# A change to a kernel

A Trainium2 kernel in raw Bass. Each change is traced through the code before it is run; then its result is given, and at the end why.

## The inputs

From the reference program:

~~~python
D_MODEL = 1024
BATCH = 1
SEQ = 1024
DEPTH = 1
CHUNK = 64
CONV_DIM = 512
CONV_WIDTH = 31
SB_HEADS = 8
SB_HEAD_DIM = 64
SB_DIM = SB_HEADS * SB_HEAD_DIM
Q_BLOCK = 128
N_BRANCH = 2
PEER_HEADS = 8
PEER_KEY_DIM = 256
PEER_HALF = PEER_KEY_DIM // 2
N_KEYS = 128
N_EXPERTS = N_KEYS * N_KEYS
PEER_TOPK = 16
TOKEN_BLOCK = 128
LN_EPS = 1e-5
DEEPNORM_ALPHA = (2.0 * DEPTH) ** 0.25
DEEPNORM_BETA = (8.0 * DEPTH) ** -0.25
COL_CONV = 0
COL_Q = COL_CONV + 2 * CONV_DIM
COL_K = COL_Q + SB_DIM
COL_V = COL_K + SB_DIM
COL_GATE = COL_V + SB_DIM
IN_COLS = COL_GATE + N_BRANCH * D_MODEL
kernel_name = "hybrid_conv_stickbreak_peer_deepnorm"
_drawn_inputs = setup_inputs
def setup_inputs(seed: int = 0) -> dict:
    key = jax.random.key(seed)
    ks = jax.random.split(key, 24)
    L, D = DEPTH, D_MODEL
    f32 = jnp.float32
    nrm = lambda k, shape, s: jax.random.normal(k, shape, f32) * s
    x = jax.random.normal(ks[0], (BATCH, SEQ, D), f32)
    w_in = nrm(ks[1], (L, D, IN_COLS), D ** -0.5)
    col_scale = jnp.ones((IN_COLS,), f32).at[COL_V:COL_GATE].set(DEEPNORM_BETA)
    w_in = w_in * col_scale
    b_in = nrm(ks[2], (L, IN_COLS), 0.02)
    conv_w_dw = nrm(ks[3], (L, CONV_WIDTH, CONV_DIM), CONV_WIDTH ** -0.5)
    conv_b_dw = nrm(ks[4], (L, CONV_DIM), 0.02)
    conv_ln_g = 1.0 + nrm(ks[5], (L, CONV_DIM), 0.02)
    conv_ln_b = nrm(ks[6], (L, CONV_DIM), 0.02)
    conv_w_pw2 = nrm(ks[7], (L, CONV_DIM, D), DEEPNORM_BETA * CONV_DIM ** -0.5)
    conv_b_pw2 = nrm(ks[8], (L, D), 0.02)
    sb_w_o = nrm(ks[9], (L, SB_DIM, D), DEEPNORM_BETA * SB_DIM ** -0.5)
    w_out = nrm(ks[10], (L, D, D), DEEPNORM_BETA * D ** -0.5)
    b_out = nrm(ks[11], (L, D), 0.02)
    ln1_g = 1.0 + nrm(ks[12], (L, D), 0.02)
    ln1_b = nrm(ks[13], (L, D), 0.02)
    peer_w_q = nrm(ks[14], (L, D, PEER_HEADS * PEER_KEY_DIM), D ** -0.5)
    peer_keys_1 = nrm(ks[15], (L, PEER_HEADS, N_KEYS, PEER_HALF), PEER_HALF ** -0.5)
    peer_keys_2 = nrm(ks[16], (L, PEER_HEADS, N_KEYS, PEER_HALF), PEER_HALF ** -0.5)
    peer_u = nrm(ks[17], (L, N_EXPERTS, D), D ** -0.5)
    peer_v = nrm(ks[18], (L, N_EXPERTS, D), DEEPNORM_BETA)
    ln2_g = 1.0 + nrm(ks[19], (L, D), 0.02)
    ln2_b = nrm(ks[20], (L, D), 0.02)
    return {"x": x, "w_in": w_in, "b_in": b_in,
            "conv_w_dw": conv_w_dw, "conv_b_dw": conv_b_dw,
            "conv_ln_g": conv_ln_g, "conv_ln_b": conv_ln_b,
            "conv_w_pw2": conv_w_pw2, "conv_b_pw2": conv_b_pw2,
            "sb_w_o": sb_w_o, "w_out": w_out, "b_out": b_out,
            "ln1_g": ln1_g, "ln1_b": ln1_b,
            "peer_w_q": peer_w_q, "peer_keys_1": peer_keys_1, "peer_keys_2": peer_keys_2,
            "peer_u": peer_u, "peer_v": peer_v,
            "ln2_g": ln2_g, "ln2_b": ln2_b}
def setup_inputs(seed=0):
    import zlib
    import numpy as np
    out = dict(_drawn_inputs(seed))
    spreads = {}
    factors = {'b_in': 3.204,
     'conv_b_dw': 3.484,
     'conv_ln_g': 4.199,
     'conv_ln_b': 4.323,
     'conv_b_pw2': 2.834,
     'ln2_g': 2.836,
     'ln2_b': 2.949}
    for name, (base, spread) in spreads.items():
        noise = np.random.default_rng([zlib.crc32(name.encode()), seed]).standard_normal(out[name].shape)
        drawn = base * np.exp(spread * noise) if base else spread * noise
        out[name] = __import__('jax').numpy.asarray(drawn.astype(out[name].dtype))
    for name, factor in factors.items():
        out[name] = (out[name] * factor).astype(out[name].dtype)
    return out
~~~

## The kernel

This version passes the check below. Parts that the changes do not touch are left out, as marked.

~~~python
import math
from contextlib import ExitStack
import concourse.bass as bass
from concourse import mybir
F32 = mybir.dt.float32
F32R = mybir.dt.float32r
BF16 = mybir.dt.bfloat16
U32 = mybir.dt.uint32
ALU = mybir.AluOpType
ACT = mybir.ActivationFunctionType
AX_X = mybir.AxisListType.X
P = 128
D = 1024
S = 1024
KD = D // P
NB = S // P
HALF = 512
# ... lines 18 to 20 left out
PAD = TAPS - 1
HEADS = 8
DH = 64
PAIRS = HEADS // 2
PH = 8
NKEY = 128
TOPK = 16
NEG = -3.0e38
EPS = 1e-5
ALPHA = 2.0 ** 0.25
RING = 8
DIAGS = 4
BLK = 4
QUAD = 32
# ... lines 35 to 42 left out
class Steps:
    def __init__(self, eng, sem, base=0, started=None):
        self.eng, self.sem, self.base, self.n, self.started = eng, sem, base, 0, started
    def link(self, ins):
        ins.then_inc(self.sem, 1)
        self.n += 1
        if self.started is None:
# ... lines 50 to 55 stand in the diff
    eng.wait_ge(sem, value)
# ... lines 57 to 63 stand in the diff
PART0 = 9 * STEPS
TAPS0 = 2 * STEPS + 7
TAP_STEPS = 8 * STEPS - TAPS0, 2 * STEPS - 2
# ... lines 67 to 74 left out
STICK_STEPS = (6, 5, 5, 4)
def width(n):
    return (NB - UNITS[n][1]) * P
def stick_step(u):
    G = ATT0 + u // BLK * sum(STICK_STEPS) + sum(STICK_STEPS[:u % BLK])
# ... lines 80 to 88 left out
SLABS = ([(0, h) for h in range(PH)] + [(0, h) for h in range(ALONE)] + [(1, h) for h in range(PH)]
         + [(1, h) for h in range(ALONE_LATE)])
LATE_SLAB = PH + ALONE
# ... lines 92 to 103 left out
def slab_blocks(i):
    if slab_alone(i):
        return 0, 1
    return (1, BLK) if PH <= i < LATE_SLAB or i >= LATE_SLAB + PH else (0, BLK)
def slab_in_turn(t):
# ... lines 109 to 116 stand in the diff
            return ctx.enter_context(nc.semaphore(name))
        LOW, HIGH = 96, 205
        def overlay(name, first, last, dt):
            with ExitStack() as below:
                if first:
                    below.enter_context(nc.sbuf_tensor(name + "_below", [P, first * KB], F32))
                return below.enter_context(nc.sbuf_tensor(name, [P, (last - first) * KB], dt))
        arena_low = overlay("arena_low", 0, LOW, F32)
        arena_high = overlay("arena_high", LOW, HIGH, F32)
        x_hi_bytes = overlay("x_hi_bytes", 64, 80, F32R)
        wv_hi_bytes = overlay("wv_hi_bytes", 80, 96, F32R)
        w_bytes = overlay("w_bytes", 112, 144, F32R)
        branch_w_bytes = overlay("branch_w_bytes", 144, 160, F32R)
# ... lines 130 to 135 stand in the diff
            arena, first = (arena_low, 0) if kib < LOW else (arena_high, LOW)
            flat = arena[:, int((kib - first) * KB):int((kib - first) * KB) + n]
            if len(shape) == 1:
                return flat
            if len(shape) == 2:
                return flat.rearrange("p (a b) -> p a b", b=shape[1])
            return flat.rearrange("p (a b c) -> p a b c", b=shape[1], c=shape[2])
# ... lines 143 to 168 left out
        def split_products(out, w_pair, x_pair, first, last):
            (w_hi, w_lo), (x_hi, x_lo) = w_pair, x_pair
            nc.tensor.matmul(out, w_hi, x_hi, start=first, stop=False)
            nc.tensor.matmul(out, w_hi, x_lo, start=False, stop=False)
            return nc.tensor.matmul(out, w_lo, x_hi, start=False, stop=last)
# ... lines 174 to 186 left out
        x1 = [at(80, BLK, D), at(32, BLK, D)]
# ... lines 188 to 192 left out
        x1T = at(48, BLK, KD, P)
# ... lines 194 to 212 left out
        store = at(160, BLK - 1, PH, 2 * NKEY)
        ln2_g_bc = at(184, D)
        ln2_b_bc = at(188, D)
        pre2 = at(192, D)
# ... lines 217 to 220 left out
        live = at(200, 2 * NKEY)
        gates = at(201, BLK * PH, TOPK)
        idx_f = at(203, TOPK)
        top_v = at(203.125, 2, TOPK)
        soft = at(203.25, TOPK)
# ... lines 226 to 231 stand in the diff
        q_bias8 = small("q_bias8", [CC])
        ones_row = ctx.enter_context(nc.sbuf_tensor("ones_row", [1, P], F32))
        stats = small("stats", [2, 6])
# ... lines 235 to 243 left out
        idx_now = small("idx_now", [TOPK], U32)
        top_i = small("top_i", [2, TOPK], U32)
        pos = small("pos", [TOPK], U32)
# ... lines 247 to 252 stand in the diff
        ps = ctx.enter_context(nc.psum_tensor("ps", [P, 8, HALF], F32))
        ps_flat = ps[:, :, :].rearrange("p a b -> p (a b)")
        xT_in = [sem(f"xT_in{k}") for k in range(KD)]
        cols_in = sem("cols_in")
        w_in = [sem(f"w_in{j}") for j in range(4)]
        wv_in = sem("wv_in")
        bv_in = sem("bv_in")
        v_read = sem("v_read")
        proj_done = sem("proj_done")
        psum_read = [sem(f"psum_read{j}") for j in range(4)]
        v_done = sem("v_done")
# ... lines 264 to 277 left out
        z_done = sem("z_done")
        rest_done = sem("rest_done")
        beta_done = sem("beta_done")
        stick_zero = sem("stick_zero")
        starts_ready = sem("starts_ready")
        stick_done = sem("stick_done")
        att_done = sem("att_done")
        turned = sem("turned")
        att_kq_done = sem("att_kq_done")
        av_done = sem("av_done")
        out_read = sem("out_read")
        wgate_in = [sem(f"wgate_in{j}") for j in range(2)]
        wbranch_in = [sem(f"wbranch_in{j}") for j in range(4)]
        gates_done = sem("gates_done")
# ... lines 292 to 297 left out
        w_rounded = sem("w_rounded")
        w_split = sem("w_split")
        branch_done = sem("branch_done")
        sigs_ready = sem("sigs_ready")
        mix_step = sem("mix_step")
        mixed = sem("mixed")
        wout_in = [sem(f"wout_in{j}") for j in range(2)]
# ... lines 305 to 321 left out
        q_ready = sem("q_ready")
        score_psum = sem("score_psum")
        score_ready = sem("score_ready")
# ... lines 325 to 337 left out
        y_read = sem("y_read")
        ln2_step = sem("ln2_step")
        var2_ready = sem("var2_ready")
        std2_ready = sem("std2_ready")
        out_ready = sem("out_ready")
# ... lines 343 to 345 left out
        stored = sem("stored")
# ... lines 347 to 357 left out
        wconv_in = [sem(f"wconv_in{j}") for j in range(2)]
# ... lines 359 to 373 left out
        branch_late = sem("branch_late")
# ... lines 375 to 380 stand in the diff
        def query_bank(i):
            return 2 if i < 2 else 4
# ... lines 383 to 389 stand in the diff
            return {early: [0], early + 1: [1], late: [2], late + 1: [3, 4]}.get(G, [])
        def row_bank(n):
            return 6 if n == 4 else 4
        def row_of(pb):
            return ((pb + BLK) % NB) * P
        @block.sync
        def _(sp_eng):
            sp_eng.dma_start(w_ring[:, 0, :, :].rearrange("p a b -> p (a b)"), w_proj_d[0, :, :]).then_inc(w_in[0], 16)
            for k in range(KD):
                sp_eng.dma_start(xT[:, k, :], xT_d[:, k, 0, :]).then_inc(xT_in[k], 16)
            sp_eng.dma_start(cols[:, :], cols_d).then_inc(cols_in, 16)
            for j in range(1, 4):
                sp_eng.dma_start(w_ring[:, j, :, :].rearrange("p a b -> p (a b)"), w_proj_d[j, :, :]).then_inc(w_in[j], 16)
            sp_eng.dma_start(w_v, w_v_d).then_inc(wv_in, 16)
            sp_eng.dma_start(bv_early, bv_d.partition_broadcast(P)).then_inc(bv_in, 16)
# ... lines 405 to 413 left out
            def load_conv(c, j):
# ... lines 415 to 418 left out
                src = w_proj_d[2 * c + j, :, :].rearrange("p (a b) -> p a b", b=HALF)
# ... lines 420 to 452 left out
            def store_out(pb):
                sp_eng.wait_ge(out_ready, pb + 1)
                sp_eng.dma_start(out_d[row_of(pb):row_of(pb) + P, :], pre2).then_inc(stored, 16)
# ... lines 456 to 533 left out
            load_slab(LATE_SLAB + 1)
            load_slab(LATE_SLAB + 2)
# ... lines 536 to 548 stand in the diff
                pool.sem_inc(s, START)
            for j in range(CC):
                pool.memset(conv_in[:, j, HALF:HALF + PAD], 0.0).then_inc(pad_ready, 1)
            pool.memset(mean_w[1], 1.0 / CONV).then_inc(consts, 1)
# ... lines 553 to 558 stand in the diff
                                          pattern=[[-1, n]], channel_multiplier=1)
# ... lines 560 to 568 left out
            pool.wait_ge(v_read, BLK)
            pool.memset(starts[:, P:HALF], 0.0).then_inc(starts_ready, 1)
            pool.tensor_copy(starts[:, 0:P], ident).then_inc(starts_ready, 1)
# ... lines 572 to 586 left out
        def _(pe):
# ... lines 588 to 787 left out
            def scores(i):
# ... lines 789 to 798 left out
                for j in range(j0, j1):
                    for half in range(2):
# ... lines 801 to 805 left out
                        last = nc.tensor.matmul(out, q, keys[:, half * P:(half + 1) * P], start=True, stop=True,
                                                skip_group_check=True)
                last.then_inc(score_psum, 1)
            def experts(t, g):
# ... lines 810 to 812 left out
                pe.wait_ge(diag_ready, t * TOPK + 2 * g + 2)
                for turn in range(4):
                    s, h = 2 * g + turn // 2, turn % 2
                    cs = slice(D + h * HALF, D + (h + 1) * HALF)
                    for r in range(P // QUAD):
                        out = (r + turn) % 4 * QUAD
                        rows = slice(r * QUAD, (r + 1) * QUAD)
                        last = nc.tensor.matmul(ps[out:out + QUAD, y_bank(t // PH) + turn, :], diag[rows, s % DIAGS, :],
                                                ring[rows, s % RING, cs], start=fresh, stop=False, skip_group_check=True)
# ... lines 822 to 833 stand in the diff
                    pe.wait_ge(odd_copied, 2 * pb + (1 if turn == 1 else 2))
                    if turn == 3:
                        pe.wait_ge(merged, 2 * pb + 1)
                    for r in range(P // QUAD):
                        src = (r + turn) % 4 * QUAD
                        rows, out = slice(src, src + QUAD), slice(r * QUAD, (r + 1) * QUAD)
                        last = nc.tensor.matmul(ps[out, y + turn % 2, :], quad_eye[rows, :], part[rows, :],
                                                start=(turn == 1), stop=False, skip_group_check=True)
                    if turn == 1:
                        last.then_inc(merged, 1)
                last.then_inc(merged, 1)
# ... lines 845 to 1001 left out
            def spread(n):
                if n == 0:
                    pe.wait_ge(rows_in, 64)
                    pe.wait_ge(score_ready, PH)
# ... lines 1006 to 1012 left out
                for h in range(2):
# ... lines 1014 to 1019 stand in the diff
# ... lines 1020 to 1033 left out
            pe.wait_ge(wout_in[0], 16)
            wout_mm(0, 0, CC)
            pe.wait_ge(wout_in[1], 16)
# ... lines 1037 to 1042 left out
            queries_block(1)
# ... lines 1044 to 1052 stand in the diff
                    if t == 0 and 2 <= g < 6:
# ... lines 1054 to 1059 left out
                    select(t, g)
# ... lines 1061 to 1068 stand in the diff
                nc.scalar.activation(w1_hi_r[:, j, :, :], w_ring[:, j, :, :], ACT.Copy).then_inc(w1_rounded, 1)
            act.wait_ge(w_in[0], 16)
            round_w1(0)
            for k in range(KD):
                act.wait_ge(xT_in[k], 16)
                nc.scalar.activation(x_hi_r[:, k, :], xT[:, k, :], ACT.Copy).then_inc(x_rounded, 1)
# ... lines 1075 to 1244 left out
            def odd_out(pb):
                for s in (RING - 1, RING - 3):
                    act.wait_ge(expert_used[s], START + (pb + 1) * 2 * PH)
                if pb == 0:
                    act.wait_ge(conv_late_done, 3)
                else:
                    act.wait_ge(stored, pb * 16)
                act.wait_ge(idx_ready, START + 2 * min((pb + 1) * PH + 1, TURNS))
                y = y_bank(pb)
                nc.scalar.activation(pre2.rearrange("p (a b) -> p a b", b=HALF), ps[:, y + 1:y + 4:2, :],
                                     ACT.Copy).then_inc(odd_copied, 1)
                nc.scalar.activation(onehot_row, ps[:, y + 2, :], ACT.Copy).then_inc(odd_copied, 1)
            def finish_std(pb):
                act.wait_ge(var2_ready, pb + 1)
                nc.scalar.activation(std[:, :], mv[:, 1:2], ACT.Sqrt, bias=eps_col[:, :]).then_inc(std2_ready, 1)
# ... lines 1260 to 1320 left out
            def beside(t, g):
# ... lines 1322 to 1354 left out
                j, o = divmod(G - OUT0, 4)
                if 1 <= j <= BLK and o == 0:
# ... lines 1357 to 1362 stand in the diff
                    return
# ... lines 1364 to 1392 left out
            for half in range(2):
                hs = slice(half * NKEY, (half + 1) * NKEY)
                act.wait_ge(q_psum, half + 1)
                nc.scalar.activation(qT_block[:, half, :], ps[:, 2 + half, 0:P], ACT.Copy).then_inc(q_ready, 1)
                if half == 0:
                    act.wait_ge(turned_half, 3)
                else:
                    act.wait_ge(score_psum, 1)
                nc.scalar.activation(live[:, hs], ps[:, 4 + half, 0:NKEY],
                                     ACT.Copy).then_inc(x1T_half if half == 0 else score_ready, 1)
# ... lines 1403 to 1406 left out
            for t in range(TURNS):
# ... lines 1408 to 1414 stand in the diff
                    expert_weights(t, g, steps)
                    if t == 1 and g == 0:
                        x1T_out(1)
# ... lines 1418 to 1436 stand in the diff
            nc.vector.memset(half_col[:, :], 0.5).then_inc(eps_ready, 1)
            def split_w1(i):
                j = i % 4
                dve.wait_ge(w1_rounded, i + 1)
                nc.vector.tensor_tensor(w1_lo_r[:, j, :, :], w_ring[:, j, :, :], w1_hi_r[:, j, :, :].bitcast(F32),
                                        ALU.subtract).then_inc(w1_split, 1)
            split_w1(0)
            for k in range(KD):
                dve.wait_ge(x_rounded, k + 1)
                nc.vector.tensor_tensor(x_lo_r[:, k, :], xT[:, k, :], x_hi_r[:, k, :].bitcast(F32),
                                        ALU.subtract).then_inc(x_split, 1)
# ... lines 1448 to 1453 left out
            def conv_tap(steps, c, k):
                tap = c * TAPS + C_CW + k
                src = conv_in[:, c, PAD - k:PAD - k + HALF]
# ... lines 1457 to 1460 left out
                else:
                    ins = nc.vector.scalar_tensor_tensor(out=out, in0=src, scalar=cols[:, tap:tap + 1], in1=out,
# ... lines 1463 to 1586 left out
            def norm_stats(tile, steps, var_ready):
                for h in range(2):
                    last = nc.vector.bn_stats(stats[:, h, :], tile[:, h * HALF:(h + 1) * HALF])
                steps.link(last)
                nc.vector.bn_aggr(mv[:, :], stats[:, :, :].rearrange("p a b -> p (a b)")).then_inc(var_ready, 1)
            def norm_centre(tile, g_bc, var_ready, turn):
                dve.wait_ge(var_ready, turn + 1)
                nc.vector.scalar_tensor_tensor(out=tile, in0=tile, scalar=mv[:, 0:1], in1=g_bc, op0=ALU.subtract, op1=ALU.mult)
            def norm_rstd(steps, std_ready, turn):
                dve.wait_ge(std_ready, turn + 1)
                steps.link(nc.vector.reciprocal(rstd[:, :], std[:, :]))
            def norm_scale(out, tile, b_bc):
                return nc.vector.scalar_tensor_tensor(out=out, in0=tile, scalar=rstd[:, 0:1], in1=b_bc, op0=ALU.mult, op1=ALU.add)
# ... lines 1600 to 1615 left out
            def x1_norm(pb):
# ... lines 1617 to 1622 left out
                for half in range(2):
                    hs = slice(half * HALF, (half + 1) * HALF)
# ... lines 1625 to 1635 left out
            for m in range(KD):
                if m + 2 < KD:
                    split_branch(m + 2)
                if m == KD - 1:
# ... lines 1640 to 1645 stand in the diff
                b, h = r // PH % BLK, head_of(r)
                return live if b == 0 else store[:, b - 1, h, :]
            def topk_half(steps, r, half, k):
                s_half = score_of(r)[:, half * NKEY:(half + 1) * NKEY]
                top = top_v[:, half, 8 * k:8 * k + 8]
# ... lines 1651 to 1654 left out
            def topk_pairs(steps, r, k):
                cf = cand.rearrange("p a b -> p (a b)")
                top = top_s[:, 8 * k:8 * k + 8]
# ... lines 1658 to 1666 left out
            def expert_index(steps, r, k):
                oh = onehot.rearrange("p k (a j) -> p k a j", a=2)
# ... lines 1669 to 1707 left out
            def y_out(pb):
                c, j = pb // BLK, pb % BLK
                dve.wait_ge(merged, 2 * pb + 2)
                nc.vector.scalar_tensor_tensor(out=pre2, in0=x1[c][:, j, :], scalar=ALPHA, in1=ps_flat[:, y_bank(pb) * HALF:(y_bank(pb) + 2) * HALF],
                                               op0=ALU.mult, op1=ALU.add).then_inc(y_read, 1)
            def finish(pb, part):
                if part == 0:
                    dve.wait_ge(y_read, pb + 1)
                    norm_stats(pre2, Steps(dve, ln2_step, pb * 2), var2_ready)
                if part == 1:
# ... lines 1718 to 1729 stand in the diff
                dve.wait_ge(conv_a_psum, c + 1)
# ... lines 1731 to 1733 left out
                nc.vector.scalar_tensor_tensor(out=conv_in_late[c % 2][:, 0:HALF], in0=ps[:, 6, :], scalar=cols[:, C_A + c:C_A + c + 1],
                                               in1=conv_in_late[c % 2][:, 0:HALF], op0=ALU.add, op1=ALU.mult).then_inc(glu_late_done, 1)
                nc.vector.tensor_copy(conv_in_late[c % 2][:, HALF:HALF + PAD], pads[c]).then_inc(pads_late, 1)
                dve.wait_ge(pads_late, c + 1)
            def late_tap(i):
                c, k = divmod(i, TAPS)
                tap = C_CW + c * TAPS + k
                src, out = conv_in_late[c % 2][:, PAD - k:PAD - k + HALF], conv_h[0][:, c, :]
# ... lines 1742 to 1744 left out
                else:
                    ins = nc.vector.scalar_tensor_tensor(out=out, in0=src, scalar=cols[:, tap:tap + 1], in1=out,
# ... lines 1747 to 1846 left out
            assert steps.n == FIRST_STEPS, steps.n
# ... lines 1848 to 1858 stand in the diff
                            pick(t + 1, 4 + g, steps)
# ... lines 1860 to 1868 left out
                    if t + 1 < TURNS and g == 5:
                        softmax(t + 1)
# ... lines 1871 to 1880 stand in the diff
    import concourse.bacc as bacc
    from concourse.bass_utils import run_bass_kernel_spmd
    def arr(a):
        return np.asarray(a)[0]
# ... lines 1885 to 1897 left out
    data = {
# ... lines 1899 to 1906 left out
        "slabs": np.concatenate([
            ktile(arr(peer_w_q)).reshape(P, KD, PH, 2 * P).transpose(2, 0, 1, 3).reshape(PH, P, KD * 2 * P),
# ... lines 1909 to 1914 stand in the diff
        "b_out": arr(b_out), "ln1_g": arr(ln1_g), "ln1_b": arr(ln1_b), "ln2_g": arr(ln2_g), "ln2_b": arr(ln2_b),
    }
    nc = bacc.Bacc("TRN2", target_bir_lowering=False, num_devices=1)
    arrays, aps = {}, []
    for name, a in data.items():
        a = np.ascontiguousarray(a)
# ... lines 1921 to 1926 stand in the diff
~~~

## The check

Each version is built for the chip and then run in the instruction-level simulator with its race detector on. The run must end, and the outputs must be finite and agree with the reference within bounds. A version can fail by a data race, a semaphore race, a deadlock, NaN or inf, wrong values, a read of memory that it has not written, or a refusal by the build. The simulator fills memory that was never written with NaN and refuses most reads of bytes that still belong to an earlier tile.

## Change 1, to the kernel above

~~~diff
--- before.py
+++ after.py
@@ -50,6 +50,11 @@
             self.eng.wait_ge(self.sem, self.base + self.n)
         else:
             wait_alone(self.eng, self.sem, self.base + self.n, self.started)
+class Again:
+    def __init__(self, sem, spent):
+        self.sem, self.spent = sem, spent
+def wait_again(eng, again, value):
+    eng.wait_ge(again.sem, again.spent + value)
 def wait_alone(eng, sem, value, started):
     value = eng.to_reg(value)
     eng.wait_ge(started, 1)
@@ -57,7 +62,9 @@
 UNITS = [(p, b) for p in range(PAIRS) for b in range(BLK, NB)]
 NU = len(UNITS)
 GROUP = 4
-TURNS = NB * PH
+DENSE = 2
+GB = NB - DENSE
+TURNS = GB * PH
 STEPS = TOPK // 2
 ALONE = 3
 ALONE_LATE = 1
@@ -109,8 +116,24 @@
     if t <= LATE_SLAB - 3:
         return t + 2
     return t - 30 + LATE_SLAB if 30 <= t < 30 + PH + ALONE_LATE else None
-def build(nc, xT_d, x_d, w_proj_d, w_v_d, w_mix_d, w_out_d, slabs_d, uv_d, cols_d, bv_d,
-          b_out_d, ln1_g_d, ln1_b_d, ln2_g_d, ln2_b_d, out_d):
+U0 = 39 * 8
+U_STEPS, V_STEPS = 41, 31
+PICK0 = 32 * 8
+PICK_PARTS = 5
+NT = NKEY
+CH = 8
+GROUPS = DENSE * P // 4
+G_STEP0 = 24
+def u_first(s):
+    return NT * s // U_STEPS
+def v_first(v):
+    return NT * v // V_STEPS
+def w_step(c):
+    return U_STEPS + max(v for v in range(V_STEPS) if v_first(v) <= c * CH) - 1
+def dense_head(k):
+    return (1 + k // DENSE) % PH
+def build(nc, xT_d, x_d, w_proj_d, w_v_d, w_mix_d, w_out_d, slabs_d, uv_d, ut_d, cols_d, bv_d,
+          b_out_d, ln1_g_d, ln1_b_d, ln2_g_d, ln2_b_d, g_d, act_d, out_d):
     ctx = ExitStack()
     with ctx:
         def sem(name):
@@ -130,6 +153,8 @@
         branch_x_bytes = overlay("branch_x_bytes", 24, 56, F32R)
         w1_hi_bytes = overlay("w1_hi_bytes", 96, 112, F32R)
         x_lo_bytes = overlay("x_lo_bytes", 160, 176, F32R)
+        w_lo_bytes = overlay("w_lo_bytes", 0, 16, F32R)
+        w_hi2_bytes = overlay("w_hi2_bytes", 48, 64, F32R)
         ctx.enter_context(nc.sbuf_tensor("arenas", [P, HIGH * KB], F32))
         def at(kib, *shape):
             n = math.prod(shape)
@@ -226,6 +251,29 @@
         two_eyes = at(203.5, 2 * P)
         ident = two_eyes[:, 0:P]
         quad_eye = at(204.5, QUAD)
+        u_slot = [at(64 + 4 * i, KD, P) for i in range(8)]
+        v_raw = [at(64 + 4 * i, D) for i in range(4)]
+        v_lo_r = [x_hi_bytes[:, i * D:(i + 1) * D] for i in range(4)]
+        v_hi_r = [wv_hi_bytes[:, i * D:(i + 1) * D] for i in range(4)]
+        act_out = [at(8 * i, CH, DENSE * P) for i in range(2)]
+        act_in = [at(8 * i, CH, DENSE * P) for i in range(2)]
+        w_lo_c = [w_lo_bytes[:, i * 2 * D:(i + 1) * 2 * D].rearrange("p (a b) -> p a b", b=DENSE * P) for i in range(2)]
+        w_hi_c = [w_hi2_bytes[:, i * 2 * D:(i + 1) * 2 * D].rearrange("p (a b) -> p a b", b=DENSE * P) for i in range(2)]
+        g_in = [at(16 + 8 * i, 16, CH * 16) for i in range(2)]
+        g_out = [at(168 + 8 * i, NKEY, 16) for i in range(2)]
+        hot = at(16, 2, 4, 2 * P)
+        d_onehot = at(25, TOPK, 2 * TOPK)
+        d_cand = at(27, TOPK, TOPK)
+        picks = at(28, DENSE, 3, P)
+        picksT = at(25, DENSE, 3, P)
+        d_top_v = at(31, 2, TOPK)
+        d_top_s = at(31.125, TOPK)
+        d_soft = at(31.1875, TOPK)
+        d_den, d_rden = at(31.25, 1), at(31.2578125, 1)
+        d_top_i = at(31.3125, 2, TOPK).bitcast(U32)
+        d_pos = at(31.4375, TOPK).bitcast(U32)
+        d_pos_ab = at(31.5, TOPK, 2).bitcast(U32)
+        dense_y = [at(64 + 4 * j, D) for j in range(DENSE)]
         def small(name, shape, dt=F32):
             return ctx.enter_context(nc.sbuf_tensor(name, [P] + shape, dt))
         cols = small("cols", [N_COLS])
@@ -247,6 +295,7 @@
         pos_ab = small("pos_ab", [TOPK, 2], U32)
         iota16 = small("iota16", [TOPK])
         iota_i = small("iota_i", [TOPK], mybir.dt.int32)
+        iota128 = small("iota128", [P])
         top_s = small("top_s", [TOPK])
         den = small("den", [1])
         rden = small("rden", [1])
@@ -375,6 +424,28 @@
         mix_late_step = sem("mix_late_step")
         mixed_late = sem("mixed_late")
         rows_spread = sem("rows_spread")
+        u_in = [Again(xT_in[i], 32 if i < PAIRS else 16) for i in range(8)]
+        u_used = Again(z_done, 32)
+        act_ready = Again(rest_done, 32)
+        act_stored = [Again(wout_in[i], 16) for i in range(2)]
+        d_step = Again(beta_done, 32)
+        d_shifted = Again(stick_done, 32)
+        d_exp = Again(att_done, 32)
+        picked = Again(turned, 32)
+        picks_turned = Again(v_done, 4)
+        picks_ready = Again(v_read, 4)
+        hot_ready = Again(att_kq_done, 32)
+        g_psum = Again(av_done, 16)
+        g_read = Again(out_read, 4)
+        g_stored = [Again(wv_in, 16), Again(bv_in, 16)]
+        v_in = [Again(wbranch_in[i], 32) for i in range(4)]
+        v_rounded = Again(gates_done, 16)
+        v_lo_done = Again(sigs_ready, 16)
+        v_used = Again(branch_done, 8)
+        chunk_in = [Again(wconv_in[i], 64) for i in range(2)]
+        w_mul = Again(mix_step, 8)
+        w_high = Again(w_rounded, 24)
+        w_low = Again(w_split, 24)
         block = ctx.enter_context(nc.Block())
         TOPK_STEPS = 19
         FIRST_STEPS = 22
@@ -383,7 +454,7 @@
         def score_bank(i):
             return 5 if slab_alone(i) else 6
         def y_bank(pb):
-            return 4 if pb > BLK and pb % 2 == 1 else 0
+            return 0
         spread_rows = [ln2_g_bc, ln2_b_bc, b_out_bc[1], ln1_g_bc[1], ln1_b_bc[1]]
         def rows_at(G):
             early, late = 6 * STEPS, OUT0 - 2
@@ -536,13 +607,61 @@
             store_out(3)
             for i in range(LATE_SLAB + 3, len(SLABS)):
                 load_slab(i)
-            for pb in range(BLK, NB - 1):
-                store_out(pb)
-            for half in range(2):
-                hs = slice(half * HALF, (half + 1) * HALF)
-                sp_eng.wait_ge(out_ready, NB + half)
-                sp_eng.dma_start(out_d[row_of(NB - 1):row_of(NB - 1) + P, hs], pre2[:, hs]).then_inc(stored, 16)
-            sp_eng.wait_ge(stored, 16 * (NB + 1))
+            def load_u(n):
+                if n == 0:
+                    sp_eng.wait_ge(score_psum, len(SLABS))
+                if n >= 8:
+                    wait_again(sp_eng, u_used, n - 7)
+                sp_eng.dma_start(u_slot[n % 8].rearrange("p a b -> p (a b)"), ut_d[n, :, :]).then_inc(u_in[n % 8].sem, 16)
+            def store_act(c):
+                wait_again(sp_eng, act_ready, CH * (c + 1))
+                sp_eng.dma_start(act_d[c, :, :], act_out[c % 2].rearrange("p a b -> p (a b)")).then_inc(act_stored[c % 2].sem, 16)
+            def store_g(i):
+                wait_again(sp_eng, g_read, 4 * (i + 1))
+                sp_eng.dma_start(g_d[i, :, :], g_out[i % 2].rearrange("p a b -> p (a b)")).then_inc(g_stored[i % 2].sem, 16)
+            def load_v(n):
+                if n < 4:
+                    wait_again(sp_eng, u_used, NT - 7 + n)
+                else:
+                    wait_again(sp_eng, v_used, n - 3)
+                sp_eng.dma_start(v_raw[n % 4], uv_d[n * P:(n + 1) * P, D:2 * D]).then_inc(v_in[n % 4].sem, 16)
+            def load_chunk(c):
+                if c == 0:
+                    for i in range(2):
+                        wait_again(sp_eng, act_stored[i], 16 * NT // CH // 2)
+                        wait_again(sp_eng, g_stored[i], 16 * 16 // 2)
+                if c >= 2:
+                    wait_again(sp_eng, v_used, CH * (c - 1))
+                src = g_d[:, :, c * CH * 16:(c + 1) * CH * 16].rearrange("a p b -> p a b")
+                sp_eng.dma_start(g_in[c % 2], src).then_inc(chunk_in[c % 2].sem, 16)
+                sp_eng.dma_start(act_in[c % 2].rearrange("p a b -> p (a b)"), act_d[c, :, :]).then_inc(chunk_in[c % 2].sem, 16)
+            for n in range(NT):
+                load_u(n)
+                if n % CH == 0 and n >= 2 * CH:
+                    store_act(n // CH - 2)
+                for i in range(16):
+                    if n == u_first(G_STEP0 + i + 1) + 8:
+                        store_g(i)
+                if n == u_first(17) + 8:
+                    store_out(BLK)
+            store_act(NT // CH - 2)
+            for i in range(16):
+                if u_first(G_STEP0 + i + 1) + 8 >= NT:
+                    store_g(i)
+            for n in range(4):
+                load_v(n)
+            store_act(NT // CH - 1)
+            load_chunk(0)
+            load_chunk(1)
+            for n in range(4, NT):
+                if n % CH == 4 and CH < n < NT - CH:
+                    load_chunk(n // CH + 1)
+                load_v(n)
+            store_out(GB - 1)
+            for j in range(DENSE):
+                sp_eng.wait_ge(out_ready, GB + 1 + j)
+                sp_eng.dma_start(out_d[row_of(GB + j):row_of(GB + j) + P, :], dense_y[j]).then_inc(stored, 16)
+            sp_eng.wait_ge(stored, 16 * NB)
         @block.gpsimd
         def _(pool):
             for s in psum_read + expert_used + [idx_ready, idx_copied]:
@@ -553,6 +672,7 @@
             pool.memset(ones_row[:, :], 1.0).then_inc(consts, 1)
             pool.memset(two_eyes, 0.0).then_inc(pool_step, 1)
             pool.memset(quad_eye, 0.0).then_inc(pool_step, 1)
+            pool.iota(live[:, 0:P].bitcast(mybir.dt.int32), pattern=[[1, P]], base=0, channel_multiplier=0)
             pool.iota(iota_i[:, :], pattern=[[1, TOPK]], base=0, channel_multiplier=0).then_inc(consts, 1)
             def ones_where(tile, n, base):
                 return pool.affine_select(out=tile, in_=tile, compare_op=ALU.not_equal, fill=1.0, base=base,
@@ -822,12 +942,8 @@
                     if h == 1:
                         last.then_inc(expert_used[s % RING], 1)
             def banks_free(pb):
-                if pb <= BLK and pb >= 1:
+                if pb >= 1:
                     pe.wait_ge(y_read, pb)
-                if pb == BLK + 1:
-                    pe.wait_ge(score_ready, len(SLABS))
-                if pb > BLK + 1:
-                    pe.wait_ge(y_read, pb - 1)
             def merge(pb):
                 y = y_bank(pb)
                 for turn, part in ((1, pre2[:, 0:HALF]), (2, onehot_row), (3, pre2[:, HALF:2 * HALF])):
@@ -1014,6 +1130,62 @@
                     last = nc.tensor.matmul(ps[:, row_bank(n) + h, :], ones_row[:, :],
                                             spread_rows[n][0:1, h * HALF:(h + 1) * HALF], start=True, stop=True)
                 last.then_inc(rows_psum, 1)
+            def turn_picks():
+                pe.wait_ge(score_ready, len(SLABS))
+                wait_again(pe, picked, DENSE * PH)
+                for i in range(DENSE * 3):
+                    last = nc.tensor.transpose(ps_flat[:, 6 * HALF + i * P:6 * HALF + (i + 1) * P], picks[:, i // 3, i % 3, :], ident)
+                last.then_inc(picks_turned.sem, 1)
+            def u_tile(n):
+                if n == 0:
+                    pe.wait_ge(q_ready, 2 * len(SLABS))
+                if n >= 4:
+                    wait_again(pe, act_ready, n - 3)
+                wait_again(pe, u_in[n % 8], 16 * (n // 8 + 1))
+                o = n % 2 * 2 * P
+                for k in range(KD):
+                    last = nc.tensor.matmul(ps[:, 4 + n % 4 // 2, o:o + 2 * P], u_slot[n % 8][:, k, :],
+                                            x1T[:, BLK - DENSE:BLK, k, :], start=(k == 0), stop=(k == KD - 1),
+                                            skip_group_check=True)
+                last.then_inc(u_used.sem, 1)
+            def g_group(i):
+                wait_again(pe, hot_ready, i + 1)
+                if i == 0:
+                    wait_again(pe, picks_ready, 1)
+                if i >= 2:
+                    wait_again(pe, g_read, i - 1)
+                for q in range(4):
+                    last = nc.tensor.matmul(ps[:, 6 + i % 2, q * P:(q + 1) * P], hot[:, i % 2, q, 0:P],
+                                            hot[:, i % 2, q, P:2 * P], start=True, stop=True, skip_group_check=True)
+                last.then_inc(g_psum.sem, 1)
+            def v_tile(n):
+                if n == 0:
+                    wait_again(pe, act_ready, NT)
+                    wait_again(pe, g_read, GROUPS)
+                if n % CH == 0:
+                    wait_again(pe, w_low, n // CH + 1)
+                wait_again(pe, v_lo_done, n + 1)
+                c, i = n // CH, n % CH
+                for j in range(DENSE):
+                    js = slice(j * P, (j + 1) * P)
+                    for h in range(2):
+                        hs = slice(h * HALF, (h + 1) * HALF)
+                        last = split_products(ps[:, 4 + 2 * j + h, :], (w_hi_c[c % 2][:, i, js], w_lo_c[c % 2][:, i, js]),
+                                              (v_hi_r[n % 4][:, hs], v_lo_r[n % 4][:, hs]), n == 0, n == NT - 1)
+                last.then_inc(v_used.sem, 1)
+            def dense(s):
+                if s == G_STEP0:
+                    turn_picks()
+                if 0 <= s < U_STEPS:
+                    for n in range(u_first(s), u_first(s + 1)):
+                        u_tile(n)
+                if G_STEP0 <= s < G_STEP0 + 16:
+                    for i in range(4 * (s - G_STEP0), 4 * (s - G_STEP0) + 4):
+                        g_group(i)
+                v = s - U_STEPS
+                if 0 <= v < V_STEPS:
+                    for n in range(v_first(v), v_first(v + 1)):
+                        v_tile(n)
             def select(t, g):
                 i = slab_in_turn(t)
                 if i is None:
@@ -1044,9 +1216,7 @@
             scores(1)
             for t in range(TURNS):
                 for g in range(STEPS):
-                    if t % PH == 0 and 1 <= t // PH <= BLK and g == 0:
-                        merge(t // PH - 1)
-                    if t % PH == 0 and t // PH > BLK and g == 1:
+                    if t % PH == 0 and t >= PH and g == 0:
                         merge(t // PH - 1)
                     if t == 0 and g == 0:
                         wout_mm(2, 0, KD)
@@ -1061,8 +1231,9 @@
                     beside(t, g)
                     for n in rows_at(t * STEPS + g):
                         spread(n)
+                    dense(t * STEPS + g - U0)
                     experts(t, g)
-            merge(NB - 1)
+            merge(GB - 1)
         @block.scalar
         def _(act):
             def round_w1(j):
@@ -1357,6 +1528,52 @@
                     std1(BLK + j - 1)
                 if 1 <= j <= BLK and o == 2:
                     x1T_out(BLK + j - 1)
+            def dense_act(n):
+                c = n // CH
+                wait_again(act, u_used, n + 1)
+                if n % CH == 0 and c >= 2:
+                    wait_again(act, act_stored[c % 2], 16 * (c // 2))
+                o = n % 2 * 2 * P
+                nc.scalar.activation(act_out[c % 2][:, n % CH, :], ps[:, 4 + n % 4 // 2, o:o + 2 * P],
+                                     ACT.Gelu).then_inc(act_ready.sem, 1)
+            def g_group(i):
+                wait_again(act, g_psum, i + 1)
+                b, q = i // 4, 4 * (i % 4)
+                if i % 4 == 0 and b >= 2:
+                    wait_again(act, g_stored[b % 2], 16 * (b // 2))
+                nc.scalar.activation(g_out[b % 2][:, :, q:q + 4], ps[:, 6 + i % 2, :].rearrange("p (t a) -> p a t", a=P),
+                                     ACT.Copy).then_inc(g_read.sem, 1)
+            def round_v(n):
+                wait_again(act, v_in[n % 4], 16 * (n // 4 + 1))
+                if n < 4:
+                    wait_again(act, u_used, NT - 3 + n)
+                nc.scalar.activation(v_hi_r[n % 4], v_raw[n % 4], ACT.Copy).then_inc(v_rounded.sem, 1)
+            def dense(G):
+                k, part = divmod(G - PICK0, PICK_PARTS)
+                if 0 <= k < DENSE * PH and part == 3:
+                    wait_again(act, d_shifted, k + 1)
+                    nc.scalar.activation(d_soft, d_soft, ACT.Exp, accum_out=d_den).then_inc(d_exp.sem, 1)
+                s = G - U0
+                if s == G_STEP0:
+                    wait_again(act, picks_turned, 1)
+                    nc.scalar.activation(picksT.rearrange("p a b c -> p (a b c)"), ps_flat[:, 6 * HALF:6 * HALF + DENSE * 3 * P],
+                                         ACT.Copy).then_inc(picks_ready.sem, 1)
+                if 0 <= s < U_STEPS:
+                    for n in range(u_first(s), u_first(s + 1)):
+                        dense_act(n)
+                if G_STEP0 <= s < G_STEP0 + 16:
+                    for i in range(4 * (s - G_STEP0), 4 * (s - G_STEP0) + 4):
+                        g_group(i)
+                v = s - U_STEPS
+                if -1 <= v < V_STEPS:
+                    for n in range(v_first(v) + 2 if v >= 0 else 0, min(v_first(v + 1) + 2, NT)):
+                        round_v(n)
+                for c in range(NT // CH):
+                    if s == w_step(c):
+                        wait_again(act, w_mul, c + 1)
+                        if c == 0:
+                            wait_again(act, u_used, NT)
+                        nc.scalar.activation(w_hi_c[c % 2], act_in[c % 2], ACT.Copy).then_inc(w_high.sem, 1)
             def select(t, g):
                 i = slab_in_turn(t)
                 if i is None:
@@ -1408,7 +1625,7 @@
                 act.wait_ge(gates_ready, t + 1)
                 steps = Steps(act, gelu_step, t * TOPK)
                 for g in range(STEPS):
-                    if t % PH == 0 and 1 <= t // PH <= BLK and g == 0:
+                    if t % PH == 0 and t >= PH and g == 0:
                         odd_out(t // PH - 1)
                     if g == 4 and t + 1 < TURNS:
                         soft_exp(t + 1)
@@ -1418,19 +1635,19 @@
                         x1T_out(2)
                     if t == 1 and g == 1:
                         x1T_out(3)
-                    if t % PH == 0 and t // PH > BLK and g == 0:
-                        odd_out(t // PH - 1)
                     if t % PH == 0 and t >= 1 and g == 4:
                         finish_std(t // PH - 1)
                     select(t, g)
                     beside(t, g)
                     for n in rows_at(t * STEPS + g):
                         spread_out(n)
+                    dense(t * STEPS + g)
                     if t == 0 and g in (1, 6):
                         std1(2 + g // 4)
                 assert steps.n == TOPK
-            odd_out(NB - 1)
-            finish_std(NB - 1)
+            odd_out(GB - 1)
+            for pb in range(GB - 1, NB):
+                finish_std(pb)
         @block.vector
         def _(dve):
             nc.vector.memset(eps_col[:, :], EPS).then_inc(eps_ready, 1)
@@ -1640,6 +1857,7 @@
                     x1_residual(0)
                 mix(m)
             dve.wait_ge(consts, 6)
+            nc.vector.tensor_copy(iota128[:, :], live[:, 0:P].bitcast(mybir.dt.int32))
             nc.vector.tensor_copy(iota16[:, :], iota_i[:, :]).then_inc(iota_ready, 1)
             dve.wait_ge(iota_ready, 1)
             def score_of(r):
@@ -1718,12 +1936,95 @@
                     norm_centre(pre2, ln2_g_bc, var2_ready, pb)
                 if part == 2:
                     norm_rstd(Steps(dve, ln2_step, pb * 2 + 1), std2_ready, pb)
-                if part == 3 and pb + 1 < NB:
+                if part == 3:
                     norm_scale(pre2, pre2, ln2_b_bc).then_inc(out_ready, 1)
-                if part == 3 and pb + 1 == NB:
-                    for half in range(2):
-                        hs = slice(half * HALF, (half + 1) * HALF)
-                        norm_scale(pre2[:, hs], pre2[:, hs], ln2_b_bc[:, hs]).then_inc(out_ready, 1)
+            def dense_finish(j):
+                pb, y = GB + j, dense_y[j]
+                wait_again(dve, v_used, NT)
+                nc.vector.scalar_tensor_tensor(out=y, in0=x1[1][:, pb - BLK, :], scalar=ALPHA,
+                                               in1=ps_flat[:, (4 + 2 * j) * HALF:(6 + 2 * j) * HALF],
+                                               op0=ALU.mult, op1=ALU.add).then_inc(y_read, 1)
+                dve.wait_ge(y_read, pb + 1)
+                norm_stats(y, Steps(dve, ln2_step, pb * 2), var2_ready)
+                norm_centre(y, ln2_g_bc, var2_ready, pb)
+                norm_rstd(Steps(dve, ln2_step, pb * 2 + 1), std2_ready, pb)
+                norm_scale(y, y, ln2_b_bc).then_inc(out_ready, 1)
+            def dense_pick(k, part, steps):
+                h, j = dense_head(k), k % DENSE
+                scores = store[:, BLK - DENSE - 1 + j, h, :]
+                if part == 0:
+                    dve.wait_ge(score_ready, LATE_SLAB + h + 1 if h >= ALONE_LATE else len(SLABS))
+                if part < 2:
+                    s_half = scores[:, part * NKEY:(part + 1) * NKEY]
+                    for i in range(2):
+                        top = d_top_v[:, part, 8 * i:8 * i + 8]
+                        steps.link(nc.vector.max(top, s_half))
+                        steps.link(nc.vector.max_index(d_top_i[:, part, 8 * i:8 * i + 8], top, s_half))
+                        if i == 0:
+                            steps.link(nc.vector.match_replace(s_half, top, s_half, NEG))
+                if part == 2:
+                    cf = d_cand.rearrange("p a b -> p (a b)")
+                    steps.link(nc.vector.tensor_tensor(d_cand, d_top_v[:, 0, :].unsqueeze(2).to_broadcast([P, TOPK, TOPK]),
+                                                       d_top_v[:, 1, :].unsqueeze(1).to_broadcast([P, TOPK, TOPK]), ALU.add))
+                    for i in range(2):
+                        top = d_top_s[:, 8 * i:8 * i + 8]
+                        steps.link(nc.vector.max(top, cf))
+                        steps.link(nc.vector.max_index(d_pos[:, 8 * i:8 * i + 8], top, cf))
+                        if i == 0:
+                            steps.link(nc.vector.match_replace(cf, top, cf, NEG))
+                    nc.vector.tensor_scalar(d_soft, d_top_s, d_top_s[:, 0:1], None, ALU.subtract).then_inc(d_shifted.sem, 1)
+                if part == 3:
+                    oh = d_onehot.rearrange("p k (a j) -> p k a j", a=2)
+                    nc.vector.tensor_scalar(d_pos_ab[:, :, 0], d_pos, 4, None, ALU.logical_shift_right)
+                    steps.link(nc.vector.tensor_scalar(d_pos_ab[:, :, 1], d_pos, 15, None, ALU.bitwise_and))
+                    steps.link(nc.vector.tensor_tensor(
+                        oh, d_pos_ab.unsqueeze(3).to_broadcast([P, TOPK, 2, TOPK]),
+                        iota16[:, :].unsqueeze(1).unsqueeze(1).to_broadcast([P, TOPK, 2, TOPK]), ALU.is_equal))
+                    steps.link(nc.vector.tensor_tensor(
+                        oh, oh, d_top_i.unsqueeze(1).to_broadcast([P, TOPK, 2, TOPK]), ALU.mult))
+                    steps.link(nc.vector.tensor_reduce(picks[:, j, 0:2, h * TOPK:(h + 1) * TOPK].rearrange("p a k -> p k a"),
+                                                       oh, AX_X, ALU.add))
+                if part == 4:
+                    wait_again(dve, d_exp, k + 1)
+                    steps.link(nc.vector.reciprocal(d_rden, d_den))
+                    nc.vector.tensor_scalar(picks[:, j, 2, h * TOPK:(h + 1) * TOPK], d_soft, d_rden, None,
+                                            ALU.mult).then_inc(picked.sem, 1)
+            def hot_group(i):
+                if i == 0:
+                    wait_again(dve, picks_ready, 1)
+                if i >= 2:
+                    wait_again(dve, g_psum, i - 1)
+                j = i // (P // 4)
+                for q in range(4):
+                    t = 4 * i + q - j * P
+                    nc.vector.tensor_scalar(hot[:, i % 2, q, 0:P], iota128[:, :], picksT[:, j, 1, t:t + 1], None, ALU.is_equal)
+                    last = nc.vector.tensor_scalar(hot[:, i % 2, q, P:2 * P], iota128[:, :], picksT[:, j, 0, t:t + 1],
+                                                   picksT[:, j, 2, t:t + 1], ALU.is_equal, ALU.mult)
+                last.then_inc(hot_ready.sem, 1)
+            def dense(G):
+                k, part = divmod(G - PICK0, PICK_PARTS)
+                if 0 <= k < DENSE * PH:
+                    dense_pick(k, part, pick_steps)
+                s = G - U0
+                if G_STEP0 <= s < G_STEP0 + 16:
+                    for i in range(4 * (s - G_STEP0), 4 * (s - G_STEP0) + 4):
+                        hot_group(i)
+                now = [c for c in range(NT // CH) if s == w_step(c)]
+                for c in now:
+                    wait_again(dve, chunk_in[c % 2], 32 * (c // 2 + 1))
+                    a = act_in[c % 2].rearrange("p i (b t) -> p i b t", t=16)
+                    nc.vector.tensor_tensor(a, a, g_in[c % 2].rearrange("p b (i t) -> p i b t", t=16),
+                                            ALU.mult).then_inc(w_mul.sem, 1)
+                v = s - U_STEPS
+                if -1 <= v < V_STEPS:
+                    for n in range(v_first(v) + 2 if v >= 0 else 0, min(v_first(v + 1) + 2, NT)):
+                        wait_again(dve, v_rounded, n + 1)
+                        nc.vector.tensor_tensor(v_lo_r[n % 4], v_raw[n % 4], v_hi_r[n % 4].bitcast(F32),
+                                                ALU.subtract).then_inc(v_lo_done.sem, 1)
+                for c in now:
+                    wait_again(dve, w_high, c + 1)
+                    nc.vector.tensor_tensor(w_lo_c[c % 2], act_in[c % 2], w_hi_c[c % 2].bitcast(F32),
+                                            ALU.subtract).then_inc(w_low.sem, 1)
             def late_glu(c):
                 if c >= 2:
                     dve.wait_ge(conv_late_done, c - 1)
@@ -1848,11 +2149,12 @@
             softmax(0)
             x1_block(1)
             next_steps = Steps(dve, topk_step, FIRST_STEPS)
+            pick_steps = Steps(dve, d_step.sem, d_step.spent)
             for t in range(TURNS):
                 steps, next_steps = next_steps, Steps(dve, topk_step, FIRST_STEPS + (t + 1) * TOPK_STEPS)
                 for g in range(STEPS):
                     dots(t, g)
-                    if t % PH == 0 and t >= 1 and g == (1 if t // PH > BLK else 0):
+                    if t % PH == 0 and t >= 1 and g == 0:
                         y_out(t // PH - 1)
                     if t + 1 < TURNS and g < 4:
                         if picked_early(t + 1):
@@ -1871,10 +2173,13 @@
                     if t == 0 and g in (1, 6):
                         x1_block(2 + g // 4)
                     beside(t, g)
+                    dense(t * STEPS + g)
                 assert t + 1 == TURNS or steps.n == TOPK_STEPS
-            y_out(NB - 1)
+            y_out(GB - 1)
             for part in range(4):
-                finish(NB - 1, part)
+                finish(GB - 1, part)
+            for j in range(DENSE):
+                dense_finish(j)
 def kernel(x, w_in, b_in, conv_w_dw, conv_b_dw, conv_ln_g, conv_ln_b, conv_w_pw2, conv_b_pw2, sb_w_o,
            w_out, b_out, ln1_g, ln1_b, peer_w_q, peer_keys_1, peer_keys_2, peer_u, peer_v, ln2_g, ln2_b):
     import numpy as np
@@ -1909,6 +2214,7 @@
             np.stack([arr(peer_keys_1), arr(peer_keys_2)], axis=1).transpose(0, 3, 1, 2).reshape(PH, P, 2 * NKEY)],
             axis=2),
         "uv": np.concatenate([arr(peer_u), arr(peer_v)], axis=1),
+        "ut": arr(peer_u).reshape(NKEY, NKEY, KD, P).transpose(0, 3, 2, 1).reshape(NKEY, P, D),
         "cols": np.concatenate([col(bi[0:col_v]), col(bi[col_g:]), col(arr(conv_b_pw2)), col(arr(conv_b_dw)),
                                 col(arr(conv_ln_g)), col(arr(conv_ln_b)), taps], axis=1),
         "bv": bi[col_v:col_g].reshape(1, -1),
@@ -1921,6 +2227,8 @@
         arrays[f"{name}_dram"] = a
         aps.append(nc.dram_tensor(f"{name}_dram", a.shape, mybir.dt.from_np(a.dtype), kind="ExternalInput").ap())
     out = nc.dram_tensor("out_dram", (S, D), F32, kind="ExternalOutput").ap()
-    build(nc, *aps, out)
+    spread = nc.dram_tensor("spread_dram", (16, P, 16 * NKEY), F32).ap()
+    acts = nc.dram_tensor("acts_dram", (NT // CH, P, CH * DENSE * P), F32).ap()
+    build(nc, *aps, spread, acts, out)
     r = run_bass_kernel_spmd(nc, [arrays], core_ids=[0])
     return r.results[0]["out_dram"][::-1].reshape(1, S, D)
~~~

### Trace

1. Hunks in order.
- `Again`/`wait_again`: a wait at `spent + value` on a reused semaphore.
- `DENSE = 2`, `GB = 6`, `TURNS = 48`.
- Constants `U0 = 312`, `PICK0 = 256`, `U_STEPS, V_STEPS = 41, 31`, `NT = 128`, `CH = 8`, `GROUPS = 64`; new DRAM arguments.
- F32R overlays at 0–16 and 48–64 KiB.
- New SBUF views (`u_slot`, `v_*`, `act_*`, `g_*`, `hot`, `picks`, `picksT`, `d_*`, `dense_y`), `iota128`.
- `Again` objects over old semaphores.
- `y_bank` is always 0.
- SP: `load_u`, `store_act`, `store_g`, `load_v`, `load_chunk`, last stores.
- Pool: iota into `live`.
- PE: `banks_free`; `turn_picks` (banks 6–7), `u_tile` (4–5), `g_group` (6–7), `v_tile` (4–7); `merge` timing.
- ACT: `dense_act`, `g_group`, `round_v`, `dense`; `odd_out` timing.
- DVE: `iota128` copy, `dense_finish`, `dense_pick`, `hot_group`, `dense`.
- Host: `ut`, two DRAM scratch tensors.

2. Schedule. G runs to 48·8−1 = 383, so s = G−312 ends at 71 = 41+31−1; every U and V step runs. Picks take G = 256..335; `turn_picks` is at s = 24, G = 336, directly after. Groups take s = 24..39, 64 in all, equal to `GROUPS`.

3. Spent counts. `z_done` 32 against NU = 16 units: `STICK_STEPS` 6, 5, 5, 4 and widths 512, 384, 256, 128 give no visible factor of two, and the increments are left out. All `spent` values rest on omitted lines and are not judged.

4. PSUM banks 4–5. `o = n % 2 * 2 * P` and bank `4 + n % 4 // 2` give: n=0 bank 4 columns 0:256, n=1 bank 4 columns 256:512, n=2 bank 5 low, n=3 bank 5 high, n=4 bank 4 low. Every matmul has 128 stationary columns, so it writes all four quadrants.

`dense_act(n)` waits `wait_again(act, u_used, n + 1)` and reads tile n's half bank. `u_tile(n)` waits `act_ready, n - 3` only for n ≥ 4.

Can ACT read a bank while PE writes it? Trip s=0 holds `u_first(0)=0` to `u_first(1)=3`, so PE issues tiles 0, 1, 2 back to back. After tile 0, `u_used` is spent+1 and `dense_act(0)` may read bank 4 columns 0:256. `u_tile(1)` waits only on `u_in[1]` and writes bank 4 columns 256:512 with eight matmuls. Its DMA `load_u(1)` waits on nothing from ACT, and `dense_act(0)` waits for one increment, not two. No semaphore orders the pair in either direction.

Middle trip: n=65 waits `act_ready` ≥ 62, tiles 0..61 read, while ACT may be reading tile 64 in the same bank 4. Also n=64 waits for 61 reads (tiles 0..60); tile 61 sits in bank 4's high half and may still be under ACT's read. Last trip: n=127 waits for 124 reads and shares bank 5 with tile 126.

The Trainium skill, "PSUM — Partial Sum Buffer", states that two engines on one bank × quadrant collide whether they touch the same bytes or disjoint columns, and that the guard must be by bank, not by address. The byte ranges are guarded (n−3 covers tile n−4); the bank is not. This is a bank conflict on these pairs of tiles.

5. Does `start=(k == 0)` harm the neighbour half? The same page says the first matmul clears the written-bits of the bank, not its data. Matmuls finish in program order per "TensorE: Matmul & The Clock Gate", so tile n's group is complete before n+1 clears. Values survive.

6. Banks 6–7. `g_group(i)` on PE writes bank `6 + i % 2` after `g_read, i - 1`, the read of group i−2 in that bank. Group 0 waits `picks_ready`; group 1 follows it on PE, after the 768-column read of banks 6–7. `turn_picks` waits `score_ready, len(SLABS)`. Here whole banks alternate, and the suspicion closes. `v_tile(0)` waits `act_ready, NT` and `g_read, GROUPS` before taking banks 4–7.

7. SBUF aliases at 16–32 KiB. `picksT` (25–28) overlays `d_onehot` and `d_cand`; it is written after `picks_turned`, itself after `picked` = 16, whose last increment follows linked steps on those tiles. `hot` is 2048 floats, 16–24. `g_in` (16–32) loads after `g_stored` 128 on both slots, hence after all `g_read`. `g_out` (168–184) overlays `store[:, 1]` and `store[:, 2]`, the dense scores, and its first write follows `picks_ready`. `store[:, 0]` (160–168) stays for block 5.

8. `u_slot` covers 64–96, including `x1[0]` at 80–96. `load_u(0)` follows `store_out(3)` on SP, which waited `out_ready` 4, after `y_out(3)`. What else lives in 64–80, 0–16 and 16–32 at that time is left out.

9. Slots of V. `load_v(n<4)` waits `u_used` 121+n: slot n last held tile 120+n, covered. `round_v(n<4)` writes 80+4n, tile 124+n, and waits 125+n, covered. `v_lo_r` is `v_raw` in place; refill waits `v_used, n - 3`. `x1T` at 48–64 is overwritten by `w_hi_c[0]` only after `u_used, NT`.

10. Order on SP. `store_out(4)` sits at n = 53+8 = 61; `load_u(61)` needs tile 53, issued at s=17, G=329, after `merge(4)` at G=320. ACT waits `stored` 80 only in `odd_out(5)`, after the loop. `store_g(i)` for i up to 13 follows `load_u(u_first(25+i)+8)`, which needs the first tile of step 25+i. ACT needs `g_stored` for b=i at step 26+i. PE reaches step 25+i without it; no cycle forms. `store_act(c)` comes at n = 8c+16 and is needed at tile 8c+16; `load_u(8c+16)` needs tile 8c+8 only. In `load_chunk(0)`, `16 * NT // CH // 2` = 128 is eight stores per slot, matched by `store_act(15)` just before. `stored` ends at 6+2 = 8 stores, 128.

11. V phase. `v_first(v) = 128v//31`. `w_step(0)` = 40; `w_step(1)`: `v_first(2)=8`, so 42; tile 8 runs at s=43. Chunk 2 loads after `v_used` 8 (end of s=42) and `w_step(2)` = 44. At v=−1 `v_first(0)+2 = 2` rounds tiles 0, 1. `round_v(n+2)` needs `load_v`, which needs `v_used` n−1 within the same step, fed by DVE's per-tile subtraction; the chain advances. `chunk_in` is waited at 32 per pair, the full count.

12. Same-engine neighbours. `d_soft` subtraction follows the linked `max_index`; `dense_finish` waits `y_read` before the stats. The new Pool iota carries no increment and relies on the next iota's `consts`; both are writes to different tiles, and each core keeps FIFO order, a weaker link but with no cross-core read. `iota128` is covered by `iota_ready` on the following copy. `d_soft` is rewritten at the next part 2 after DVE waited `d_exp` in part 4.

13. Operands. Each DVE instruction has at most one PSUM input; two pointer scalars in `hot_group` are both fp32; `u_tile` outputs 256 columns within a bank; transposes of 128 columns stay inside banks 6 and 7. `iota128` adds 512 bytes per partition; the total of the small tensors cannot be formed.

14. Weighing. Counts, slot reuse and queue order close on printed lines. The fault that stands is step 4: ACT's Gelu read of one half of bank 4 is unordered with PE's write of the other half, from tile 1 on, on every schedule. A detector that compared bytes alone would let it through, which leaves room for a pass. The forecast is a data race by PSUM bank conflict.

Verdict before the run: it fails with a data race (chance of passing: 27 in 100).

### Result

The version failed with a data race.

~~~text
PsumBankConflict: PSUM bank conflict (core 0): Activation READ(ps) and the earlier PE WRITE(ps) both use PSUM bank 4, partitions 0-31, and nothing orders them: the earlier instruction is PE instruction #7802 and engine Activation is only synchronized with PE instructions through #7794.
Prior Instruction I-9624 :  PE Matmult out=[dt.float32@ps_set+2304:[[4096, 128], [1, 256]]] in=[dt.float32@arena_low_set+15232:[[24576, 128], [1024, 2], [1, 128]], dt.float32@arena_low_set+18304:[[24576, 128], [1, 128]]] start_tensor_calc=False stop_tensor_calc=True tile_size=(128, 128) tile_position=(0, 0)  update:S[z_done]++1
Current Instruction I-18694 : ACT Activation wait:S[z_done]>=33 out=[dt.float32@arena_low_set:[[24576, 128], [1, 256]]] in=[dt.float32@ps_set+2048:[[4096, 128], [1, 256]], 0, 1, 0] func=ActivationFunctionType.Gelu  update:S[rest_done]++1
~~~

## Trying a fix

Step 4 already found this. `ps_set+2304` in I-9624, PE #7802, is column 256 of bank 4, where `u_tile(1)` writes; `ps_set+2048` in I-18694 is column 0, where `dense_act(0)` reads after `z_done` 33. ACT is synchronized only through #7794, the end of tile 0.

~~~diff
--- before.py
+++ after.py
@@ -1140,10 +1140,10 @@
                 if n == 0:
                     pe.wait_ge(q_ready, 2 * len(SLABS))
-                if n >= 4:
-                    wait_again(pe, act_ready, n - 3)
+                    pe.wait_ge(score_ready, len(SLABS))
+                if n >= 2:
+                    wait_again(pe, act_ready, n - 1)
                 wait_again(pe, u_in[n % 8], 16 * (n // 8 + 1))
-                o = n % 2 * 2 * P
                 for k in range(KD):
-                    last = nc.tensor.matmul(ps[:, 4 + n % 4 // 2, o:o + 2 * P], u_slot[n % 8][:, k, :],
+                    last = nc.tensor.matmul(ps[:, 4 + n % 2, 0:2 * P], u_slot[n % 8][:, k, :],
                                             x1T[:, BLK - DENSE:BLK, k, :], start=(k == 0), stop=(k == KD - 1),
                                             skip_group_check=True)
@@ -1534,6 +1534,5 @@
                 if n % CH == 0 and c >= 2:
                     wait_again(act, act_stored[c % 2], 16 * (c // 2))
-                o = n % 2 * 2 * P
-                nc.scalar.activation(act_out[c % 2][:, n % CH, :], ps[:, 4 + n % 4 // 2, o:o + 2 * P],
+                nc.scalar.activation(act_out[c % 2][:, n % CH, :], ps[:, 4 + n % 2, 0:2 * P],
                                      ACT.Gelu).then_inc(act_ready.sem, 1)
             def g_group(i):
~~~

Consecutive tiles now take banks 4 and 5, and tile n waits for n - 1 reads, so tile n - 2, the bank's last user, has been read. The added `score_ready` wait covers the last scores' copy. PE now waits for ACT work of the same step; on printed lines that work precedes any need of that step's `experts`, so no cycle appears. The failure came at the first Gelu, so later picks, groups and V tiles are untried and may hide a second fault. Chance of passing: 66 in 100.

The patched version passed the check.

The pass confirms that whole banks alternating between `u_tile` and `dense_act` end the conflict; it was not run on a chip. The patch cures the fault. It gives up half of banks 4 and 5 for these tiles, and PE may now be only two tiles ahead of the reads instead of four. The added `score_ready` wait was never tested alone. Which bank it guards rests on `slab_alone`, which is left out, as is the body of `expert_weights` behind the forecast's "no cycle appears".

## Why change 1 failed

The rule that decides is in the Trainium skill, "PSUM — Partial Sum Buffer": two engines on one bank × quadrant collide even on disjoint columns, so the guard has to be by bank × quadrant. These tiles write all four quadrants, so here that means the whole bank. Before the change `experts` wrote whole banks of 512 columns, and in blocks 5 and 7 `banks_free` held it back from banks 4 to 7 by `score_ready` and `y_read`. A chip would be harmed whenever the two accesses overlap, with error 1004 and wrong reads (not run).

The trace in hindsight. Step 4 decided it, with the right cause and the pair that the message names. Its second case, tile 64 against the read of tile 61, is gone from the patched version too: tile 64 now follows tile 62 in its bank and waits for 63 reads, tiles 0..62. The result settles step 14's doubt: for these two engines in PSUM the detector works by bank, not by bytes. It also settles one count left open in step 3: the wait `>=33`, met by tile 0, confirms that `z_done` had spent 32. Steps 3, 8 and 13 rested in part on left-out lines; the patched version's run found no fault there, in the simulator only.

To carry over. When two matmul outputs share a PSUM bank and a quadrant, even in disjoint columns, check for every read by another engine that each PE write there is either covered by the reader's wait or itself waits for that read. Waits counted per byte range leave the neighbouring columns unguarded.
